# A change to a kernel

A Trainium2 kernel in raw Bass. Each change is traced through the code before it is run; then its result is given, and at the end why.

## The inputs

From the reference program:

~~~python
D_MODEL = 1024
BATCH = 1
SEQ = 512
DEPTH = 1
N_META = 16
POOL_WIDTH = D_MODEL // 2
POOL_WINDOWS = (2, 4, 8, 16)
POOL_GROUP = POOL_WIDTH // len(POOL_WINDOWS)
N_HEADS = 8
HEAD_DIM = 64
ATTN_WIDTH = N_HEADS * HEAD_DIM
Q_BLOCK = 128
RMS_EPS = 1e-6
IN_SIZES = (POOL_WIDTH, POOL_WIDTH, ATTN_WIDTH, ATTN_WIDTH, ATTN_WIDTH, ATTN_WIDTH, N_HEADS, D_MODEL, D_MODEL)
N_IN = 2 * POOL_WIDTH + 4 * ATTN_WIDTH + N_HEADS + 2 * D_MODEL
CHUNK = 64
TOKEN_BLOCK = 128
EPS = 1e-6
SB_HEADS = 8
SB_HEAD_DIM = 64
SB_WIDTH = SB_HEADS * SB_HEAD_DIM
MLA_HEADS = 8
MLA_NOPE_DIM = 64
MLA_ROPE_DIM = 32
MLA_QK_DIM = MLA_NOPE_DIM + MLA_ROPE_DIM
MLA_V_DIM = 64
MLA_Q_RANK = 384
MLA_KV_RANK = 256
MLA_WIDTH = MLA_HEADS * MLA_V_DIM
ROPE_THETA = 10000.0
MIX_WIDTH = SB_WIDTH + MLA_WIDTH
IN_SPLITS = (SB_WIDTH, 2 * SB_WIDTH, 3 * SB_WIDTH,
             3 * SB_WIDTH + MLA_Q_RANK,
             3 * SB_WIDTH + MLA_Q_RANK + MLA_KV_RANK)
PEER_HEADS = 8
PEER_N_KEYS = 128
def setup_inputs(seed=0):
    out = dict(first_inputs(seed))
    for name, value in second_inputs(seed + 1).items():
        if name != "x":
            out[name + "_2"] = value
    return out
def setup_inputs(seed=0):
    import zlib
    import numpy as np
    out = dict(_drawn_inputs(seed))
    spreads = {}
    factors = {'norm_g': 5.179,
     'attn_norm_2': 2.85,
     'cq_norm_2': 5.763,
     'ckv_norm_2': 3.749,
     'q_norm_2': 5.486,
     'k_norm_2': 6.265,
     'sb_out_norm_2': 5.436,
     'mla_out_norm_2': 5.411,
     'ffn_norm_2': 8.0,
     'peer_w_q_2': 5.318,
     'peer_sub_keys_2': 5.292,
     'peer_u_2': 5.856,
     'peer_v_2': 5.298}
    for name, (base, spread) in spreads.items():
        noise = np.random.default_rng([zlib.crc32(name.encode()), seed]).standard_normal(out[name].shape)
        drawn = base * np.exp(spread * noise) if base else spread * noise
        out[name] = __import__('jax').numpy.asarray(drawn.astype(out[name].dtype))
    for name, factor in factors.items():
        out[name] = (out[name] * factor).astype(out[name].dtype)
    return out
~~~

## The kernel

This version passes the check below. Parts that the changes do not touch are left out, as marked.

~~~python
from contextlib import ExitStack
from itertools import chain
import numpy as np
import concourse.bass as bass
from concourse import mybir
ALU = mybir.AluOpType
ACT = mybir.ActivationFunctionType
F32 = mybir.dt.float32
BF16 = mybir.dt.bfloat16
U32 = mybir.dt.uint32
I32 = mybir.dt.int32
U16 = mybir.dt.uint16
AX = mybir.AxisListType.X
P = 128
D = 1024
T = 512
NT = T // P
META = 16
L = META + T
KC = D // P
H = 8
HD = 64
CH = T // P
EPS = 1e-6
NEG = -1e30
BELOW = -3e38
CQ, CKV, ROPE = 384, 256, 32
LAT = CQ + CKV + ROPE
QK = 96
NK = 128
TOPK = 16
INV_FREQ = 1.0 / (np.float32(10000.0) ** (np.arange(ROPE // 2, dtype=np.float32) * np.float32(2.0 / ROPE)))
TWO_PI = 2 * np.pi
TP1 = 6.28125
TP2 = float(np.float32(np.round((TWO_PI - TP1) * 2**21) / 2**21))
TP3 = float(np.float32(TWO_PI - TP1 - TP2))
MAGIC = 1.5 * 2**23
G = 2
TG = NT // G
W = TG * P
LG = META + W
SLOTS = 5
SW = 2048
UNITS = 129
EARLY_BUFS = 6
DENSE_CHUNKS = TG * 8
EARLY_CHUNKS = 18
LAG = 2
EDGE = TOPK // 2
SUMS = TOPK + (TOPK - 1) * EDGE
HALF = NK // 2
PICK = 8
BUILDS = TG * P // PICK
def build(nc, a, out):
    ctx = ExitStack()
    with ctx:
        def sb(name, shape, dt=F32):
            return ctx.enter_context(nc.sbuf_tensor("sb_" + name, shape, dt))
        def sem(name):
            return ctx.enter_context(nc.semaphore(name))
        ident = sb("ident", [P, P])
        identb = sb("identb", [P, P], BF16)
        masks = sb("masks", [P, 3, P], BF16)
        ones = sb("ones", [P, 1])
        eps = sb("eps", [P, 1])
        eye8 = sb("eye8", [H, H])
        gains = sb("gains", [P, 64])
        gain_row = sb("gain_row", [P, D])
        qk_gain = sb("qk_gain", [P, 2, QK])
        stat = sb("stat", [P, 128])
        rstat = sb("rstat", [P, TG, 2, 2 * H])
        newton = sb("newton", [P, 2, 2 * H])
        pstat = sb("pstat", [P, 2, NT * H])
        negc = sb("negc", [H, L])
        freq = sb("freq", [P, ROPE // 2])
        trig = sb("trig", [P, 2, NT, ROPE // 2])
        angle = sb("angle", [P, 2, NT * ROPE // 2])
        posi = sb("posi", [P, NT], I32)
        posf = sb("posf", [P, NT])
        iota = sb("iota", [P, NK])
        utail = sb("utail", [P, CH, META])
        poolw = sb("poolw", [P, CH, P])
        f_w = sb("f_w", [P, KC, H])
        idx = sb("idx", [P, NT, H * TOPK], U32)
        soft = sb("soft", [P, NT, H * TOPK])
        coef = sb("coef", [P, NT, H * TOPK])
        wring = sb("wring", [P, SLOTS, SW])
        AW = nc.sbuf_bytes_remaining // 4
        arena = sb("arena", [P, AW])
        psum = ctx.enter_context(nc.psum_tensor("ps", [P, 8, 512], F32))
        def cut(at, *shape):
            n = int(np.prod(shape))
            assert at + n <= AW, (at, n, AW)
            v = arena[:, at:at + n]
            if len(shape) == 2:
                v = v.rearrange("p (a b) -> p a b", a=shape[0])
            elif len(shape) == 3:
                v = v.rearrange("p (a b c) -> p a b c", a=shape[0], b=shape[1])
            return v
        at = 0
        x1 = cut(at, TG, D); at += TG * D
        xn = cut(at, TG, D); at += TG * D
        keys_at = at
        sk, mk, sv, mv, mk_at = [], [], [], [], []
        for g in range(G):
            sk.append(cut(at, CH, W)); at += CH * W
            mk_at.append(at)
            mk.append(cut(at, H, W)); at += H * W
            sv.append(cut(at, TG, T)); at += TG * T
            mv.append(cut(at, TG, T)); at += TG * T
        first_at = keys_at + (at - keys_at) // 2
        kT = cut(first_at, CH, L)
        vtok = cut(first_at + CH * L, NT, T)
        vmeta = cut(first_at + CH * L + NT * T, T)
        assert CH * L + NT * T + T <= at - first_at
        skT_at = at
        skT = cut(at, 2 * H, P); at += 2 * H * P
        sc = cut(at, 2 * H, P); at += 2 * H * P
        spare2 = cut(at, 2, P)
        cand2 = cut(at, 2, SUMS); at += 2 * SUMS
        cand = cut(at, 2, SUMS)
        onehot = cut(at, 2 * TOPK, TOPK)
        at += 2 * TOPK * TOPK
        tops = cut(at, 4, TOPK); at += 4 * TOPK
        best = cut(at, 2, TOPK); at += 2 * TOPK
        topif = angle[:, 0, :].rearrange("p (a b) -> p a b", a=4)
        posf2 = angle[:, 1, :].rearrange("p (a b) -> p a b", a=2)
        digits = cut(at, 2, 2, TOPK); at += 4 * TOPK
        topi = cut(at, 2 * TOPK).bitcast(U16); at += 2 * TOPK
        posn = cut(at, TOPK).bitcast(U16); at += TOPK
        posab = cut(at, 2 * TOPK).bitcast(U16); at += 2 * TOPK
        tb = at
        hT = cut(tb, KC, LG)
        qT = cut(tb + KC * LG, CH, W)
        za = cut(tb + KC * LG + CH * W, CH, W)
        zp = cut(tb + KC * LG + 2 * CH * W, CH, W)
        gates_at = tb + KC * LG + 3 * CH * W
        gate = cut(gates_at, 2, KC, W)
        Pb = cut(gates_at + 2 * KC * W, 2, L)
        PT = cut(gates_at + 2 * KC * W + 2 * L, 2, 5, P)
        layer_end = gates_at + 2 * KC * W + 2 * L + 10 * P
        xs = cut(tb + KC * LG, TG, D)
        junk = cut(gates_at + 2 * KC * W, D)
        uT = cut(gates_at, CH, LG)
        win = cut(gates_at + CH * LG, 2, LG)
        lf = cut(gates_at + CH * LG + 2 * LG, 3, LG)
        xmeta = cut(gates_at + 3 * D, D)
        assert CH * LG + 5 * LG <= 3 * D
        x2T = cut(tb, KC, W)
        og = cut(tb, 2 * CH, W)
        sq = cut(tb + KC * W, CH, W)
        mq = cut(tb + KC * W + CH * W, H, W)
        scratch = tb + KC * W + CH * W + H * W
        xn2 = cut(tb + KC * LG, TG, D)
        cqt = cut(scratch, TG, LAT)
        latT = cut(scratch + TG * LAT, 10, P)
        rows_at = scratch + TG * LAT + 10 * P
        rows = [cut(rows_at + 2 * t * H * QK, 2, H, QK) for t in range(TG)]
        rtmp = cut(rows_at + 4 * H * QK, 4, H * (ROPE // 2))
        rsq = [[cut(tb + KC * W + CH * W, 2, H, QK), cut(mk_at[g] + 2 * W, 2, H, QK)] for g in range(G)]
        Pb2 = cut(scratch, 2, T)
        PT2 = cut(scratch + 2 * T, 2, 4, P)
        soft_z = cut(scratch + 4 * T, 2, T)
        relu_z = cut(scratch + 6 * T, T)
        osq = cut(scratch + 7 * T, 2, 2, P)
        njunk = cut(scratch + 4 * T, D)
        xnT = cut(scratch + 8 * T, KC, P)
# ... lines 168 to 172 left out
        after = tb + HALF * TG * P
# ... lines 174 to 182 left out
        KEYS = range(len(gathered), len(gathered) + 2 * (first_at - keys_at) // D)
        gathered += [cut(keys_at + n * D, D) for n in range(len(KEYS))]
        RING = range(len(gathered), len(gathered) + (SLOTS - 1) * SW // D)
# ... lines 186 to 188 left out
        SCORES = range(len(gathered), len(gathered) + SW // D)
        gathered += [wring[:, last_scores, e * D:(e + 1) * D] for e in range(SW // D)]
        OVER = range(len(gathered), len(gathered) + (HALF * TG * P) // D - TG - 1)
        gathered += [cut(tb + (TG + 1 + n) * D, D) for n in range(len(OVER))]
        NB = len(gathered)
# ... lines 194 to 230 left out
        def group(tag, bank, by):
            index[tag] = len(plan)
            plan.append((bank, by))
        turn = [0]
        def ring(tag, by):
            group(tag, turn[0] % 8, by)
            turn[0] += 1
        evac_sem = {"A": act_evac, "V": dve_evac}
        def evac_count(tag):
            n = index[tag]
            by = plan[n][1]
            return evac_sem[by], sum(b == by for _, b in plan[:n + 1])
        def wait_evac(eng, tag):
            s, n = evac_count(tag)
            eng.wait_ge(s, n)
        def wait_group(eng, tag):
            eng.wait_ge(dense_done, index[tag] + 1)
        def bank(tag):
            return psum[:, plan[index[tag]][0], :]
        def wait_bank(pe, tag):
            n = index[tag]
            before = [m for m in range(n) if plan[m][0] == plan[n][0]]
            if before:
                by = plan[before[-1]][1]
                pe.wait_ge(evac_sem[by], sum(b == by for _, b in plan[:before[-1] + 1]))
        GATES = [(s, c) for s in range(2) for c in range(KC // 2)]
# ... lines 257 to 290 left out
                    ring(f"x2T{g}{t}{j}", "V")
                ring(f"cq{g}{t}", "A")
                ring(f"ckv{g}{t}", "A")
            for c in range(2):
                ring(f"sq{g}{c}", "A")
            for t in range(TG):
                ring(f"cqT{g}{t}", "V")
                ring(f"ckvT{g}{t}", "V")
            for t in range(TG):
                for j in range(2):
                    ring(f"uq{g}{t}{j}", "A")
                for j in range(2):
                    ring(f"ukv{g}{t}{j}", "A")
            for name in ("sk", "sv"):
                for c in range(2):
                    ring(f"{name}{g}{c}", "A")
            for t in range(TG):
                for j in range(2):
                    for e in range(2):
                        ring(f"qkT{g}{t}{j}{e}", "A")
            if g == 0:
                for j in range(4):
                    ring(f"skT{j}", "A")
            dense_a[g] = sum(b == "A" for _, b in plan)
            dense_v[g] = sum(b == "V" for _, b in plan)
        PREP = [("xT", 0), ("xT", 1), ("q", 0), ("q", 1), ("s", 0), ("q", 2), ("s", 1), ("q", 3), ("s", 2), ("s", 3)]
        NP = len(PREP)
        PROJECT_AT = {2: (0, 1), 3: (2, 3)}
        PREP_AT = {5: (0, 1, 2), 6: (3, 4, 5), 7: (6, 7, 8)}
        w_in = a["w_in"][0]
        w_in2 = a["w_in_2"][0]
        def chunks(w):
            return w.rearrange("(c p) n -> p c n", p=P)
        U, Z, Q, K, V, ZA, F, G0, G1 = 0, 512, 1024, 1536, 2048, 2560, 3072, 3080, 4104
        units, where = [], {}
        def weight(name, src, step, free):
            where[name] = []
            for k in range(0, src.shape[1], step):
                hi = min(k + step, src.shape[1])
                where[name].append((len(units), k, hi))
                units.append((src[:, k:hi, :], free))
        def dense(tag):
            return dense_done, index[tag] + 1
        for g in range(G):
            for name, c0, tag in (("zp", Z, f"zp{g}1"), ("u", U, f"u{g}1" if g else "u03"),
                                  ("k", K, f"k{g}1" if g else "k03"), ("q", Q, f"q{g}1"),
                                  ("v", V, "vm" if g == 0 else f"v{g}1"), ("za", ZA, f"za{g}1")):
                weight(f"{name}{g}", chunks(w_in[:, c0:c0 + 512]), 4, dense(tag))
            for s, g0 in enumerate((G0, G1)):
                for j in range(2):
                    weight(f"g{g}{s}{j}", chunks(w_in[:, g0 + 512 * j:g0 + 512 * j + 512]), 4,
                           dense(f"g{g}{s}{2 * j + 1}"))
            weight(f"wup0{g}", chunks(a["w_up_pool"][0]), 2, dense(f"up1{g}3"))
            weight(f"wup1{g}", chunks(a["w_up_attn"][0]), 2, dense(f"up1{g}3"))
            weight(f"wout{g}", chunks(a["w_out"][0]), 2, dense(f"y{g}11"))
            weight(f"cqkv{g}", chunks(w_in2[:, 1536:2208]), 3, dense(f"ckv{g}1"))
            weight(f"sq{g}", chunks(w_in2[:, 0:512]), 4, dense(f"sq{g}1"))
            weight(f"uq{g}", chunks(a["w_uq_2"][0]), 2, dense(f"uq{g}11"))
            weight(f"ukv{g}", chunks(a["w_ukv_2"][0]), 2, dense(f"ukv{g}11"))
            weight(f"sk{g}", chunks(w_in2[:, 512:1024]), 4, dense(f"sk{g}1"))
            weight(f"sv{g}", chunks(w_in2[:, 1024:1536]), 4, dense(f"sv{g}1"))
            if g == 0:
                weight("subk", a["peer_sub_keys_2"][0].rearrange("c h n d -> n (c h) d"), 16, dense("skT3"))
            for t in range(TG * g, TG * g + TG):
                for kind in range(2):
                    weight(f"wo{kind}{t}", chunks(a["w_o_2"][0][512 * kind:512 * kind + 512]), 2,
                           (wo_done, 4 * t + 3 + kind))
                for j in range(4):
                    weight(f"pq{j}{t}", chunks(a["peer_w_q_2"][0][:, 512 * j:512 * j + 512]), 4,
                           (prep_mm, NP * t + PREP.index(("q", j)) + 1))
        assert len(units) == UNITS
        def slot(n):
            src = units[n][0]
            c, w = src.shape[1], src.shape[2]
            return wring[:, n % SLOTS, 0:c * w].rearrange("p (c w) -> p c w", c=c)
        def wk(name, k):
            n, k0 = [(n, k0) for n, k0, hi in where[name] if k0 <= k < hi][0]
            return slot(n)[:, k - k0, :]
        def wait_weight(pe, name, k):
            for n, k0, _ in where[name]:
                if k == k0:
                    pe.wait_ge(w_landed[n % SLOTS], 16 * (n // SLOTS + 1))
        ATT = [(i, h) for i in range(NT) for h in range(H)]
        NA = TG * H
        def wo_bank(i, n):
            return (7, 4, 5, 6)[n] if i % TG == TG - 1 else 7
        def scores_of(t):
            if t % TG == 0:
                return sc
            if t < TG:
                return x1.rearrange("p a b -> p (a b)").rearrange("p (a b) -> p a b", b=P)
            return wring[:, last_scores, :].rearrange("p (a b) -> p a b", b=P)
        def sums_of(t):
            b = (0, 2, 6, 4)[t]
            return psum[:, b:b + 2, :]
        def prep_ps(t, n):
            return psum[:, (0, 2, 1, 3)[n % 4] if t % TG == TG - 1 else 7, :]
        def meta_ps(n, i):
            if i < NT - 1:
                return psum[0:META, 4 + n % 2, 3 * P:4 * P]
            return psum[0:META, 2 * (n % 2) + 1, P:2 * P]
        CHUNKS = NT * H
        def head(kind, k, rows=range(TOPK)):
            return [(kind, k, j) for j in rows]
        V_FIRST, U_FIRST = DENSE_CHUNKS, (EARLY_CHUNKS + 1, EARLY_CHUNKS + 2)
        SHARED, V_SECOND = 18, 17
        U_SECOND = EARLY_CHUNKS + 9, EARLY_CHUNKS + 10
        BY_VECTOR = head("u", U_SECOND[0]) + head("v", SHARED, range(1, TOPK, 2)) + head("u", U_SECOND[1])
        BY_TENSOR = head("v", V_SECOND) + head("v", SHARED, range(0, TOPK, 2))
        def beside_first(b):
            return [("u", U_FIRST[b // TOPK], b % TOPK)] + ([("v", V_FIRST, b // 2)] if b % 2 else [])
        def vector_rows(b):
            return 2 if b % 4 == 3 else 1
        def tensor_rows(b):
            return 0 if b % 4 == 3 else 1
        def beside_second(b):
            v0 = sum(vector_rows(m) for m in range(b))
            t0 = sum(tensor_rows(m) for m in range(b))
            return BY_VECTOR[v0:v0 + vector_rows(b)] + BY_TENSOR[t0:t0 + tensor_rows(b)]
        WITH_TILES = range(EARLY_CHUNKS + 3, EARLY_CHUNKS + 9)
        ALL_VECTOR = range(SHARED + 1, SHARED + 1 + 2)
        LATER = [("u", k) for k in range(EARLY_CHUNKS + 11, CHUNKS)] + [("v", k) for k in ALL_VECTOR]
        LAST = range(ALL_VECTOR[-1] + 1, CHUNKS)
        order_of_dmas = [row for k in range(EARLY_CHUNKS) for row in head("u", k)]
        order_of_dmas += [("d", i, 0) for i in range(NK)] + head("u", EARLY_CHUNKS)
        order_of_dmas += [row for b in range(BUILDS) for row in beside_first(b)]
        order_of_dmas += [row for k in WITH_TILES for row in head("u", k)]
        order_of_dmas += [row for b in range(BUILDS) for row in beside_second(b)]
        order_of_dmas += [row for kind, k in LATER for row in head(kind, k)]
        order_of_dmas += [row for k in LAST for row in head("v", k)]
        place = {row: n for n, row in enumerate(order_of_dmas)}
        GATHERS = len(order_of_dmas)
        assert GATHERS == len(place) == CHUNKS * TOPK + (CHUNKS - DENSE_CHUNKS) * TOPK + NK
        LATE = EARLY_CHUNKS * TOPK
        ROWS = LATE + NK
        OPEN = place["v", LAST[0], 0]
        def on_vector(k, j):
            return k in ALL_VECTOR or k not in (V_FIRST, V_SECOND) and j % 2 == 1
        v_at, taken = {}, {False: 0, True: 0}
        for k in range(DENSE_CHUNKS, CHUNKS):
            for j in range(TOPK):
                v_at[k, j] = taken[on_vector(k, j)]
                taken[on_vector(k, j)] += 1
        tile_ring = list(RING)[:-2]
        row_ring = list(KEYS) + list(RING)[-2:]
        opening = list(KEYS) + list(range(4)) + list(RING)[-2:]
        turned = (OPEN - ROWS - len(opening)) % len(row_ring)
        last_ring = row_ring[turned:] + row_ring[:turned] + list(SCORES) + list(OVER) + tile_ring
        def buf(n):
            if n < LATE:
                return n % EARLY_BUFS
            if n < ROWS:
                return tile_ring[(n - LATE) % len(tile_ring)]
            if n < ROWS + len(opening):
                return opening[n - ROWS]
            if n < OPEN:
                return row_ring[(n - ROWS - len(opening)) % len(row_ring)]
            return last_ring[(n - OPEN) % len(last_ring)]
        uses, count_of, had, seen = {}, {}, {}, {}
        for n in range(GATHERS):
            b = buf(n)
            had[n] = seen.get(b)
            way = b, order_of_dmas[n][0] == "d"
            uses[way] = uses.get(way, 0) + 1
            count_of[n] = 16 * uses[way]
            seen[b] = n
        def wait_buffer(eng, n):
            b = buf(n)
            if had[n] is not None:
                kind, k, j = order_of_dmas[had[n]]
                if kind == "u":
                    eng.wait_ge(u_used, TOPK * k + j + 1)
                elif kind == "d":
                    eng.wait_ge(d_used, k + 1)
                else:
                    eng.wait_ge(vector_used if on_vector(k, j) else v_used, v_at[k, j] + 1)
            elif b in KEYS:
                eng.wait_ge(s2_done[0], NA * G)
                eng.wait_ge(s2_done[1], NA * G)
                eng.wait_ge(pv2_done, NA * G)
            elif b in RING:
                eng.wait_ge(prep_mm, NP * NT)
            elif b in SCORES:
                eng.wait_ge(prep_mm, NP * NT)
                eng.wait_ge(top_done, CHUNKS)
            elif b in OVER:
                eng.wait_ge(d_used, NK)
        block = ctx.enter_context(nc.Block())
        @block.sync
        def _(sp):
            for n, (src, _) in enumerate(units):
                if n >= SLOTS:
                    sp.wait_ge(*units[n - SLOTS][1])
                if n == 2:
                    sp.wait_ge(x_in, 16 * (TG + 1))
                sp.dma_start(slot(n), src).then_inc(w_landed[n % SLOTS], 16)
            table = a["peer_v_2"][0]
            for n in range(LATE, ROWS):
                i = n - LATE
                wait_buffer(sp, n)
                sp.dma_start(gathered[buf(n)], table[i * P:(i + 1) * P, :]).then_inc(tile_landed[buf(n)], 16)
            sp.wait_ge(x2_sent, 16 * TG)
            sp.wait_ge(d_used, NK)
            for t in range(TG):
                sp.dma_start(x2r[:, t, :], out[0, t * P:(t + 1) * P, :]).then_inc(x2_back, 16)
            for t in range(NT):
                sp.wait_ge(acc_read, t + 1)
                sp.dma_start(out[0, t * P:(t + 1) * P, :], ostage[:]).then_inc(out_sent, 16)
            sp.wait_ge(out_sent, 16 * NT)
        @block.gpsimd
        def _(gp):
            count = [0]
            def link(ins):
                count[0] += 1
                ins.then_inc(pool_chain, 1)
                gp.wait_ge(pool_chain, count[0])
            nc.gpsimd.memset(ones[:], 1.0)
            nc.gpsimd.memset(eps[:], EPS)
            nc.gpsimd.memset(eye8[:], 0.0)
            nc.gpsimd.memset(masks[:], 0.0)
            for j in range(ROPE // 2):
                nc.gpsimd.memset(freq[:, j:j + 1], float(INV_FREQ[j]))
            nc.gpsimd.memset(identb[:], 0.0)
            link(nc.gpsimd.memset(ident[:], 0.0))
            for m in (ident, identb):
                nc.gpsimd.affine_select(out=m[:], in_=m[:], compare_op=ALU.not_equal, fill=1.0, base=0,
                                        pattern=[[-1, P]], channel_multiplier=1)
            nc.gpsimd.affine_select(out=eye8[:], in_=eye8[:], compare_op=ALU.not_equal, fill=1.0, base=0,
                                    pattern=[[-1, H]], channel_multiplier=1)
            for m in range(2):
                nc.gpsimd.affine_select(out=masks[:, m, :], in_=masks[:, m, :], compare_op=ALU.is_ge, fill=NEG,
                                        base=-m, pattern=[[-1, P]], channel_multiplier=1)
            nc.gpsimd.iota(iota[:], [[1, NK]], base=0, channel_multiplier=0,
                           allow_small_or_imprecise_dtypes=True)
            link(nc.gpsimd.memset(masks[0:64, 2, 64:P], NEG))
            gp.sem_inc(consts, 1)
            def column(at, n, src):
                gp.dma_start(gains[:, at:at + n], src.rearrange("(c p) -> p c", p=P),
                             allow_slow_non_contiguous=True).then_inc(small_in, 16)
            gp.dma_start(f_w[:], chunks(w_in[:, F:F + H]), allow_slow_non_contiguous=True).then_inc(small_in, 16)
            gp.dma_start(gains[0:H, 40:41], a["b_forget"].rearrange("a h -> h a"),
# ... lines 532 to 556 left out
        SMALL = 16 * 13
        @block.scalar
        def _(act):
            done = [0]
            count = [0]
            def link(ins):
                count[0] += 1
                ins.then_inc(act_chain, 1)
                act.wait_ge(act_chain, count[0])
            def freed(ins, tag):
                done[0] += 1
                assert evac_count(tag) == (act_evac, done[0]), tag
                ins.then_inc(act_evac, 1)
            def root(dst, src, scale=1.0):
                link(nc.scalar.activation(dst, src, ACT.Ln, bias=eps[0:src.shape[0], :], scale=scale))
                return nc.scalar.activation(dst, dst, ACT.Exp, scale=-0.5)
            def load_x(g):
                for t in range(TG):
                    act.dma_start(xs[:, t, :], a["x"][0, (TG * g + t) * P:(TG * g + t + 1) * P, :])\
                        .then_inc(x_in, 16)
# ... lines 577 to 603 left out
                def pair(dst, c):
                    return dst[:, 2 * c:2 * c + 2, :]
                def halves(tag):
                    return bank(tag).rearrange("p (a b) -> p a b", a=2)
# ... lines 608 to 639 left out
                def copy_pT(n):
                    i = ATT[n][0]
                    act.wait_ge(pT_done, n + 1)
                    if n >= 2:
                        act.wait_ge(pv_done, n - 1)
                    w = (i + 1) * P
                    nc.scalar.copy(PT[:, n % 2, 0:i + 1, :],
                                   psum[:, 4 + n % 2, 0:w].rearrange("p (a b) -> p a b", b=P))
                    nc.scalar.copy(PT[0:META, n % 2, 4, :], meta_ps(n, i)).then_inc(pT_copied, 1)
# ... lines 649 to 774 left out
            def out_root(i):
                act.wait_ge(oms_done, i + 1)
                root(stat[:, 82:84], stat[:, 80:82], 1.0 / T).then_inc(out_rms, 1)
            def expert_norm(i):
                act.wait_ge(x2_added, 4 * i + 4)
                nc.scalar.activation(xn[:, i % TG, :], x1[:, i % TG, :], ACT.Square, scale=1 / 32,
                                     accum_out=stat[:, 84 + i:85 + i]).then_inc(p_ss, 1)
                act.wait_ge(p_ss, i + 1)
                root(stat[:, 88 + i:89 + i], stat[:, 84 + i:85 + i]).then_inc(p_rms, 1)
                if i < TG:
                    act.dma_start(out[0, i * P:(i + 1) * P, :], x1[:, i % TG, :]).then_inc(x2_sent, 16)
            def second_attention(g):
                first, end = NA * g, NA * g + NA
                def copy_pT2(p, kind):
                    i = ATT[p][0]
                    act.wait_ge(pT2_done[kind], p + 1)
                    if p:
                        act.wait_ge(pv2_done, p)
                    nc.scalar.copy(PT2[:, kind, 0:i + 1, :],
                                   psum[:, 4 + kind, 0:(i + 1) * P].rearrange("p (a b) -> p a b", b=P))\
                        .then_inc(pT2_copied[kind], 1)
# ... lines 796 to 805 left out
                def squares(q):
                    act.wait_ge(pv2_done, 2 * q + 2)
                    if q >= 2:
                        act.wait_ge(oss_done, q - 1)
                    nc.scalar.activation(osq[:, q % 2], psum[:, 6, 0:2 * P].rearrange("p (a b) -> p a b", a=2),
                                         ACT.Square).then_inc(osq_done, 1)
# ... lines 812 to 858 left out
            def exp_soft(k):
                t, c = divmod(k, H)
                cols = slice(c * TOPK, (c + 1) * TOPK)
                act.wait_ge(soft_in, k + 1)
                nc.scalar.activation(soft[:, t, cols], soft[:, t, cols], ACT.Exp,
                                     accum_out=pstat[:, 0, k:k + 1]).then_inc(soft_exp, 1)
            def gelu(k0, k1):
                t = k0 // H
                act.wait_ge(u_used, k1 * TOPK)
                cols = slice((k0 % H) * TOPK, (k0 % H + k1 - k0) * TOPK)
                nc.scalar.activation(coef[:, t, cols], coef[:, t, cols], ACT.Gelu).then_inc(gelu_done, k1 - k0)
# ... lines 870 to 892 left out
            def scaled(b):
                t, at_ = divmod(b % BUILDS * PICK, P)
                act.wait_ge(pick_ones, b + 1)
                for n in range(PICK):
                    last = nc.scalar.activation(pick_a[:, b % 2, n, :], pick_a[:, b % 2, n, :], ACT.Copy,
                                                scale=rank_t[:, 2 * TG + t, at_ + n:at_ + n + 1])
                last.then_inc(pick_scaled, 1)
            def spread(b):
                half, q = divmod(b, BUILDS)
                t, at_ = divmod(q * PICK, P)
                act.wait_ge(pick_used, b + 1)
                if half and q == 0:
                    act.wait_ge(d_used, HALF)
                nc.scalar.copy(dense_w[:, :, t, at_:at_ + PICK],
                               psum[:, 4 + b % 2, :].rearrange("p (s i) -> p i s", s=PICK)).then_inc(spread_done, 1)
# ... lines 908 to 911 left out
            nc.scalar.copy(rank_t[:, 2 * TG:3 * TG, :], psum[:, 5, 0:TG * P].rearrange("p (a b) -> p a b", b=P))\
                .then_inc(rank_copied, 1)
            for k in range(V_FIRST, EARLY_CHUNKS):
                exp_soft(k)
            gelu(V_FIRST, EARLY_CHUNKS)
            act.wait_ge(rank_copied, 2)
            beside = diagonals(V_FIRST)
            scaled(0)
            for b in range(BUILDS):
# ... lines 921 to 924 left out
                spread(b)
            for k in range(EARLY_CHUNKS, WITH_TILES[-1]):
                exp_soft(k)
                gelu(k, k + 1)
            beside = chain(diagonals(V_SECOND), diagonals(SHARED))
            scaled(BUILDS)
            for b in range(BUILDS):
# ... lines 932 to 935 left out
                spread(BUILDS + b)
            for k in range(WITH_TILES[-1], CHUNKS - 1):
                exp_soft(k)
                gelu(k, k + 1)
            for k in LAST:
                if k == LAST[2]:
                    exp_soft(CHUNKS - 1)
                    gelu(CHUNKS - 1, CHUNKS)
                for _ in diagonals(k):
                    pass
        @block.vector
        def _(dve):
            done = [0]
            count = [0]
            def link(ins):
                count[0] += 1
                ins.then_inc(dve_chain, 1)
                dve.wait_ge(dve_chain, count[0])
            def freed(ins, tag):
                done[0] += 1
                assert evac_count(tag) == (dve_evac, done[0]), tag
                ins.then_inc(dve_evac, 1)
            def refine(r, total, n=1):
                rows_, w = r.shape
                t0, t1 = newton[0:rows_, 0, 0:w], newton[0:rows_, 1, 0:w]
                link(nc.vector.scalar_tensor_tensor(t0, total, n * EPS, r, ALU.add, ALU.mult))
                link(nc.vector.scalar_tensor_tensor(t1, t0, -0.5 / n, r, ALU.mult, ALU.mult))
                link(nc.vector.scalar_tensor_tensor(r, t1, 1.5, r, ALU.add, ALU.mult))
# ... lines 964 to 1015 left out
                    last = nc.vector.max(best[:, h, 8:16], cand2[:, h, :])
                link(last)
                yield
                for h in range(2):
                    last = nc.vector.max_index(pn[:, h, 8:16], best[:, h, 8:16], cand2[:, h, :])
                link(last)
                cols = soft[:, t, 2 * j * TOPK:(2 * j + 2) * TOPK].rearrange("p (h r) -> p h r", h=2)
                nc.vector.tensor_tensor(cols, best[:], best[:, :, 0:1].to_broadcast([P, 2, TOPK]),
                                        ALU.subtract).then_inc(soft_in, 2)
                ab = posab.rearrange("p (a b) -> p a b", a=2)
                nc.vector.tensor_scalar(ab[:, 0, :], posn[:], 3, None, ALU.logical_shift_right)
                link(nc.vector.tensor_scalar(ab[:, 1, :], posn[:], EDGE - 1, None, ALU.bitwise_and))
                yield
                nc.vector.tensor_copy(topif.rearrange("p a b -> p (a b)"), topi[:])
                link(nc.vector.tensor_copy(posf2.rearrange("p a b -> p (a b)"), posab[:]))
                block_, column_ = [posf2[:, n, :].rearrange("p (h r) -> p h r", h=2) for n in range(2)]
                nc.vector.tensor_scalar(digits[:, :, 0, :], block_, 1.0, 0.0, ALU.subtract, ALU.max)
                link(nc.vector.scalar_tensor_tensor(digits[:, :, 1, :], block_, 1.0, block_, ALU.is_equal, ALU.mult))
                link(nc.vector.scalar_tensor_tensor(digits[:, :, 1, :], digits[:, :, 1, :], float(EDGE), column_, ALU.mult,
                                                    ALU.add))
                for h in range(2):
                    link(nc.vector.tensor_tensor(onehot[:], digits[:, h].rearrange("p a r -> p (a r)").unsqueeze(2)
                                                 .to_broadcast([P, 2 * TOPK, TOPK]),
                                                 iota[:, 0:TOPK].unsqueeze(1).to_broadcast([P, 2 * TOPK, TOPK]),
                                                 ALU.is_equal))
                    hot = onehot.rearrange("p (a r) b -> p a r b", a=2)
                    link(nc.vector.tensor_tensor(hot, hot, topif[:, 2 * h:2 * h + 2, :].unsqueeze(2)
                                                 .to_broadcast([P, 2, TOPK, TOPK]), ALU.mult))
                    yield
                    link(nc.vector.tensor_reduce(digits[:, h].rearrange("p a r -> p (a r)"), onehot[:], AX, ALU.add))
                link(nc.vector.scalar_tensor_tensor(digits[:, :, 0, :], digits[:, :, 0, :], float(NK), digits[:, :, 1, :],
                                                    ALU.mult, ALU.add))
                nc.vector.tensor_copy(idx[:, t, 2 * j * TOPK:(2 * j + 2) * TOPK].rearrange("p (h r) -> p h r", h=2),
                                      digits[:, :, 0, :]).then_inc(idx_ready, 2)
                topped[0] += 2
                yield
            def dots(k):
                t, c = divmod(k, H)
                for j in range(TOPK):
                    n = place["u", k, j]
                    s = c * TOPK + j
                    dve.wait_ge(landed[buf(n)], count_of[n])
                    nc.vector.tensor_tensor_reduce(out=gathered[buf(n)], in0=gathered[buf(n)],
                                                   in1=xn[:, t % TG, :], scale=1.0, scalar=0.0, op0=ALU.mult,
                                                   op1=ALU.add, accum_out=coef[:, t, s:s + 1]).then_inc(u_used, 1)
                    yield
            def weigh(k):
                t, c = divmod(k, H)
                cols = slice(c * TOPK, (c + 1) * TOPK)
                dve.wait_ge(soft_exp, k + 1)
                link(nc.vector.reciprocal(pstat[:, 1, k:k + 1], pstat[:, 0, k:k + 1]))
                dve.wait_ge(gelu_done, k + 1)
                nc.vector.scalar_tensor_tensor(coef[:, t, cols], coef[:, t, cols], pstat[:, 1, k:k + 1],
                                               soft[:, t, cols], ALU.mult, ALU.mult).then_inc(coef_done, 1)
            def rows_of_tile(t):
                return x2r[:, t, :] if t < TG else x1[:, t % TG, :]
            def added(k):
                t, c = divmod(k, H)
                for j in range(TOPK):
                    if not on_vector(k, j):
                        continue
                    n = place["v", k, j]
                    s = c * TOPK + j
                    dve.wait_ge(coef_done, k + 1)
                    dve.wait_ge(landed[buf(n)], count_of[n])
                    if v_at[k, j]:
                        dve.wait_ge(vector_used, v_at[k, j])
                    nc.vector.scalar_tensor_tensor(rows_of_tile(t), gathered[buf(n)], coef[:, t, s:s + 1],
                                                   rows_of_tile(t), ALU.mult, ALU.add).then_inc(vector_used, 1)
                    yield
            def finish(t):
                if t < TG:
                    dve.wait_ge(d_used, NK)
                    dve.wait_ge(x2_back, 16 * TG)
                else:
                    dve.wait_ge(v_used, sum(not on_vector(k, j) for k in range(DENSE_CHUNKS, H * t + H)
                                            for j in range(TOPK)))
                mine = sum(on_vector(k, j) for k in range(DENSE_CHUNKS, H * t + H) for j in range(TOPK))
                if t >= TG:
                    dve.wait_ge(vector_used, mine)
                if t:
                    dve.wait_ge(out_sent, 16 * t)
                rows_of = rows_of_tile(t)
                nc.vector.tensor_tensor(ostage[:], rows_of, sums_of(t).rearrange("p a b -> p (a b)"),
                                        ALU.add).then_inc(acc_read, 1)
            def experts():
                def tops_of(*ks):
                    for k in ks[::2]:
                        while k % H + 1 >= routed[k // H]:
                            yield
                        yield from prep_pair(k // 2)
                yield from tops_of(*range(H))
                yield from dots(0)
                for k in range(1, 1 + H // 2):
                    yield from tops_of(H + 2 * k - 2, H + 2 * k - 1)
                    yield from dots(k)
                for k in range(1 + H // 2, 2 * H):
                    yield from dots(k)
                for k in range(DENSE_CHUNKS, EARLY_CHUNKS, 2):
                    yield from tops_of(k, k + 1)
                    yield from dots(k)
                    yield from dots(k + 1)
                split()
                early_over[0] = True
                yield from tops_of(EARLY_CHUNKS, EARLY_CHUNKS + 1)
                while not dense_over[0]:
                    yield
                first_rows = dots(EARLY_CHUNKS)
                for _ in range(len(KEYS) + 4):
                    next(first_rows)
                yield from tops_of(EARLY_CHUNKS + 2, EARLY_CHUNKS + 3)
                for _ in first_rows:
                    pass
                beside = chain(*[dots(k) for k in U_FIRST])
                for b in range(BUILDS):
                    picks(b)
                    if b == 1:
                        for k in range(V_FIRST, EARLY_CHUNKS):
                            weigh(k)
                    next(beside)
                pieces = tops_of(*range(EARLY_CHUNKS + 4, 30))
                for k in WITH_TILES:
                    for j, _ in enumerate(dots(k)):
                        next(pieces, None)
                        if k == WITH_TILES[0] and j < 8:
                            next(pieces, None)
                        yield
                    weigh(k - LAG - 1)
                for _ in pieces:
                    yield
                beside = chain(dots(U_SECOND[0]), added(SHARED), dots(U_SECOND[1]))
                for b in range(BUILDS):
                    picks(BUILDS + b)
                    for _ in range(vector_rows(b)):
                        next(beside)
                for _ in beside:
                    pass
                pieces = tops_of(*range(30, CHUNKS))
                k_w = WITH_TILES[-1] - LAG
                for kind, k in LATER:
                    if kind == "u":
                        for _ in dots(k):
                            next(pieces, None)
                            yield
                        while k_w <= k - LAG:
                            weigh(k_w)
                            k_w += 1
                    else:
                        yield from added(k)
                for _ in pieces:
                    yield
                weigh(CHUNKS - 2)
                for k in LAST:
                    yield from added(k)
                    if k == LAST[2]:
                        weigh(CHUNKS - 1)
                    if k in (25, 26, 27):
                        finish(k - 25)
                finish(NT - 1)
            def split():
                dve.wait_ge(u_used, LATE)
                dve.wait_ge(idx_ready, EARLY_CHUNKS)
                both = idx[:, 0:TG, :].rearrange("p a b -> p (a b)")
                nc.vector.tensor_scalar(rank_u[:, 0, :], both, 7, None, ALU.logical_shift_right)
                link(nc.vector.tensor_scalar(rank_u[:, 1, :], both, NK - 1, None, ALU.bitwise_and))
                nc.vector.tensor_copy(rank[:], rank_u[:]).then_inc(rank_ready, 1)
            def picks(b):
                half, q = divmod(b, BUILDS)
                t, at_ = divmod(q * PICK, P)
                if b < 2:
                    dve.wait_ge(rank_copied, 2)
                else:
                    dve.wait_ge(pick_used, b - 1)
                first_, second_ = [rank_t[:, n * TG + t, at_:at_ + PICK].unsqueeze(2) for n in range(2)]
                nc.vector.tensor_tensor(pick_a[:, b % 2], first_.to_broadcast([P, PICK, HALF]),
                                        iota[:, HALF * half:HALF * (half + 1)].unsqueeze(1)
                                        .to_broadcast([P, PICK, HALF]), ALU.is_equal).then_inc(pick_ones, 1)
                nc.vector.tensor_tensor(pick_j[b % 2], second_.to_broadcast([P, PICK, NK]),
                                        iota[:].unsqueeze(1).to_broadcast([P, PICK, NK]), ALU.is_equal)\
                    .then_inc(pick_done, 1)
            stream = experts()
            def side(n):
                for _ in range(n):
                    next(stream, None)
            def first_norm(g):
                dve.wait_ge(x_in, 16 * (TG + 1) if g == 0 else 16 * (2 * TG + 1))
                dve.wait_ge(norm_rms, 1 if g == 0 else 3)
                refine(stat[:, 8 + TG * g:8 + TG * g + TG], stat[:, TG * g:TG * g + TG])
                for t in range(TG):
                    nc.vector.tensor_scalar(xs[:, t, :], xs[:, t, :], stat[:, 8 + TG * g + t:9 + TG * g + t], None,
                                            ALU.mult).then_inc(xn_done, 1)
                if g == 0:
                    dve.wait_ge(norm_rms, 2)
                    refine(stat[0:META, 12:13], stat[0:META, 4:5])
                    nc.vector.tensor_scalar(xmeta[0:META, :], xmeta[0:META, :], stat[0:META, 12:13], None, ALU.mult)\
                        .then_inc(xn_done, 1)
            def first_dense(g):
                dve.wait_ge(gain_in, 16)
                for c in (1, 3):
                    wait_group(dve, f"hT{g}{c}")
                    freed(nc.vector.tensor_tensor(hT[:, 2 * c:2 * c + 2, META:LG],
                                                  bank(f"hT{g}{c}").rearrange("p (a b) -> p a b", a=2),
                                                  gains[:, GN + 2 * c:GN + 2 * c + 2].unsqueeze(2)
                                                  .to_broadcast([P, 2, W]), ALU.mult), f"hT{g}{c}")
                if g == 0:
                    wait_group(dve, "hTm")
                    freed(nc.vector.tensor_tensor(hT[:, :, 0:META],
                                                  bank("hTm")[:, 0:P].rearrange("p (c m) -> p c m", c=KC),
                                                  gains[:, GN:GN + KC].unsqueeze(2).to_broadcast([P, KC, META]),
                                                  ALU.mult), "hTm")
                for c in range(2):
                    side(13 if g else 3)
                    dve.wait_ge(tanh_done, 4 * g + c + 1)
                    z = zp[:, 2 * c:2 * c + 2, :].rearrange("p a b -> p (a b)")
                    freed(nc.vector.scalar_tensor_tensor(z, z, 1.0, bank(f"zp{g}{c}"), ALU.add, ALU.mult), f"zp{g}{c}")
                side(10 if g else 20)
                if g:
                    nc.vector.tensor_copy(uT[:, :, 0:META], utail[:]).then_inc(pooled, 1)
                dve.wait_ge(small_in, SMALL)
                wait_group(dve, f"f{g}")
                lo = META if g else 0
                freed(nc.vector.tensor_scalar(lf[0:H, 0, lo:LG], bank(f"f{g}")[0:H, 0:LG - lo], gains[0:H, 40:41], None,
                                              ALU.add), f"f{g}")
                wait_evac(dve, f"f{g}")
                dve.sem_inc(decay_x, 1)
                wait_evac(dve, f"u{g}1" if g else "u03")
                if g == 0:
                    link(nc.vector.tensor_copy(utail[:], uT[:, :, W:LG]))
                    dve.sem_inc(pooled, 1)
                dve.wait_ge(pooled, (CH + 1) * g + 1)
                for c in range(CH):
                    src, left = uT[:, c, :], 0
                    for s in range(c + 1):
                        step = 1 << s
                        dst = win[:, s % 2, :]
                        left += step
                        link(nc.vector.tensor_tensor(dst[:, left:LG], src[:, left:LG], src[:, left - step:LG - step],
                                                     ALU.add))
                        src = dst
                    link(nc.vector.scalar_tensor_tensor(uT[:, c, META:LG], src[:, META:LG], 1.0 / (2 << c),
                                                        uT[:, c, META:LG], ALU.mult, ALU.subtract))
                    dve.sem_inc(pooled, 1)
                    side(3)
                dve.wait_ge(decay_ln, g + 1)
                lo = 0 if g == 0 else META
                link(nc.vector.tensor_scalar(lf[0:H, 0, lo:LG], lf[0:H, 0, lo:LG], 0.0, None, ALU.min))
                if g == 0:
                    nc.vector.tensor_tensor_scan(negc[:, 0:LG], lf[0:H, 1, :], lf[0:H, 0, :], 0.0, ALU.add,
                                                 ALU.subtract).then_inc(decay_done, 1)
                    link(nc.vector.tensor_scalar(gains[:, GP:GP + CH], gains[:, GP:GP + CH], 0.5, None, ALU.mult))
                    wait_group(dve, "vm")
                    freed(nc.vector.tensor_copy(vmeta[0:META, :], bank("vm")[0:META, :]), "vm")
                else:
                    nc.vector.tensor_tensor_scan(negc[:, LG:L], lf[0:H, 1, META:LG], lf[0:H, 0, META:LG],
                                                 negc[:, LG - 1:LG], ALU.add, ALU.subtract).then_inc(decay_done, 1)
                side(2 if g else 8)
                for c in range(2):
                    wait_group(dve, f"pm{g}{c}")
# ... lines 1274 to 1286 left out
                def normalise(n):
                    w = (ATT[n][0] + 1) * P + META
                    dve.wait_ge(exp_done, n + 1)
                    link(nc.vector.reciprocal(stat[:, 104 + n % 4:105 + n % 4], stat[:, 100 + n % 4:101 + n % 4]))
                    nc.vector.tensor_scalar(Pb[:, n % 2, 0:w], Pb[:, n % 2, 0:w], stat[:, 104 + n % 4:105 + n % 4],
                                            0.5, ALU.mult, ALU.mult).then_inc(norm_done, 1)
                def gated(n):
                    i, h = ATT[n]
                    dve.wait_ge(pv_done, n + 1)
                    cols = za[:, h // 2, (i % TG) * P:(i % TG + 1) * P]
                    nc.vector.tensor_tensor(cols, psum[:, 6, 0:P], cols, ALU.mult).then_inc(y_done, 1)
# ... lines 1298 to 1335 left out
                def x2T_evac(t):
                    for j in range(2):
                        tag = f"x2T{g}{t}{j}"
                        wait_group(dve, tag)
                        freed(nc.vector.tensor_tensor(x2T[:, 4 * j:4 * j + 4, t * P:(t + 1) * P],
                                                      bank(tag).rearrange("p (c t) -> p c t", c=4),
                                                      gains[:, GA2 + 4 * j:GA2 + 4 * j + 4].unsqueeze(2)
                                                      .to_broadcast([P, 4, P]), ALU.mult), tag)
# ... lines 1344 to 1389 left out
                def normal(t):
                    at = TG * g + t
                    dve.wait_ge(lat_rms, at + 1)
                    refine(stat[:, 40 + 2 * at:42 + 2 * at], stat[:, 32 + 2 * at:34 + 2 * at])
                    nc.vector.tensor_scalar(cqt[:, t, 0:CQ], cqt[:, t, 0:CQ], stat[:, 40 + 2 * at:41 + 2 * at], None,
                                            ALU.mult).then_inc(lat_norm, 1)
                    nc.vector.tensor_scalar(cqt[:, t, CQ:CQ + CKV], cqt[:, t, CQ:CQ + CKV],
                                            stat[:, 41 + 2 * at:42 + 2 * at], None, ALU.mult).then_inc(lat_norm, 1)
                def latents(t):
                    for tag, n, c0, gn in ((f"cqT{g}{t}", 3, 0, GC), (f"ckvT{g}{t}", 2, 3, GKV)):
                        wait_group(dve, tag)
                        c0 += 5 * (t % 2)
                        freed(nc.vector.tensor_tensor(latT[:, c0:c0 + n, :],
                                                      bank(tag)[:, 0:n * P].rearrange("p (c t) -> p c t", c=n),
                                                      gains[:, gn:gn + n].unsqueeze(2).to_broadcast([P, n, P]),
                                                      ALU.mult), tag)
# ... lines 1406 to 1445 left out
                def outputs(q):
                    i, h = ATT[2 * q]
                    dve.wait_ge(osq_done, q + 1)
                    for kind in range(2):
                        c = CH * kind + h // 2
                        nc.vector.tensor_scalar(og[:, c, (i % TG) * P:(i % TG + 1) * P],
                                                psum[:, 6, kind * P:(kind + 1) * P],
                                                gains[:, GSB + c:GSB + c + 1], None, ALU.mult).then_inc(og_done, 1)
                def mean_squares(i):
                    dve.wait_ge(oss_done, CH * (i + 1))
                    nc.vector.tensor_reduce(stat[:, 80:82], psum[:, 6, 2 * P:2 * P + 2 * CH]
                                            .rearrange("p (a b) -> p a b", a=2), AX, ALU.add).then_inc(oms_done, 1)
# ... lines 1458 to 1468 left out
                def prep_norm(i):
                    dve.wait_ge(p_rms, i + 1)
                    dve.wait_ge(grow_in, 16 if g == 0 else 48)
                    refine(stat[:, 88 + i:89 + i], stat[:, 84 + i:85 + i])
                    nc.vector.scalar_tensor_tensor(xn[:, i % TG, :], x1[:, i % TG, :], stat[:, 88 + i:89 + i],
                                                   gain_row[:], ALU.mult, ALU.mult).then_inc(p_xn, 1)
                def latent_max(p):
                    w = (ATT[p][0] + 1) * P
                    dve.wait_ge(s2_done[1], p + 1)
                    link(nc.vector.tensor_reduce(stat[:, 108:109], psum[:, 2 + p % 2, 0:w], AX, ALU.max, negate=True))
                    nc.vector.tensor_scalar(stat[:, 96 + p % 4:97 + p % 4], stat[:, 108:109], QK ** -0.5, None,
                                            ALU.mult).then_inc(ml_max, 1)
# ... lines 1481 to 1550 left out
        def _(pe):
            def mm(o, l, r, start, stop):
                return nc.tensor.matmul(o, l, r, start=start, stop=stop)
            def finished(ins):
                ins.then_inc(dense_done, 1)
# ... lines 1556 to 1764 left out
                def token_major(tag, name, t, lo, hi):
                    wait_bank(pe, tag)
                    for k in range(KC):
                        if t == 0 and lo == 0:
                            wait_weight(pe, name, k)
                        last = mm(bank(tag)[:, 0:hi - lo], x2T[:, k, t * P:(t + 1) * P], wk(name, k)[:, lo:hi],
                                  k == 0, k == KC - 1)
                    finished(last)
# ... lines 1773 to 1864 left out
                def sums(q):
                    pe.wait_ge(osq_done, q + 1)
                    pe.wait_ge(og_done, 2 * q + 2)
                    for kind in range(2):
                        at = 2 * P + CH * kind + q % CH
                        last = mm(psum[:, 6, at:at + 1], osq[:, q % 2, kind, :], ones[:], True, True)
                    last.then_inc(oss_done, 1)
# ... lines 1872 to 2013 left out
            for i in range(HALF):
                dense(i)
            beside = chain(weighted(V_SECOND), weighted(SHARED))
            for b in range(BUILDS):
                build(BUILDS + b)
# ... lines 2019 to 2027 left out
def kernel(**inputs):
# ... lines 2029 to 2034 left out
    for name, value in inputs.items():
        v = _np.ascontiguousarray(value)
        arrays[f"in_{name}"] = v
        aps[name] = nc.dram_tensor(f"in_{name}", v.shape, _mybir.dt.from_np(v.dtype), kind="ExternalInput").ap()
    out = nc.dram_tensor("out_0", (1, T, D), F32, kind="ExternalOutput").ap()
# ... lines 2040 to 2042 left out
~~~

## The check

Each version is built for the chip and then run in the instruction-level simulator with its race detector on. The run must end, and the outputs must be finite and agree with the reference within bounds. A version can fail by a data race, a semaphore race, a deadlock, NaN or inf, wrong values, a read of memory that it has not written, or a refusal by the build. The simulator fills memory that was never written with NaN and refuses most reads of bytes that still belong to an earlier tile.

## Change 1, to the kernel above

~~~diff
--- before.py
+++ after.py
@@ -44,7 +44,7 @@
 UNITS = 129
 EARLY_BUFS = 6
 DENSE_CHUNKS = TG * 8
-EARLY_CHUNKS = 18
+EARLY_CHUNKS = 20
 LAG = 2
 EDGE = TOPK // 2
 SUMS = TOPK + (TOPK - 1) * EDGE
@@ -408,7 +408,7 @@
             t0 = sum(tensor_rows(m) for m in range(b))
             return BY_VECTOR[v0:v0 + vector_rows(b)] + BY_TENSOR[t0:t0 + tensor_rows(b)]
         WITH_TILES = range(EARLY_CHUNKS + 3, EARLY_CHUNKS + 9)
-        ALL_VECTOR = range(SHARED + 1, SHARED + 1 + 2)
+        ALL_VECTOR = range(SHARED + 1, SHARED + 1 + 3)
         LATER = [("u", k) for k in range(EARLY_CHUNKS + 11, CHUNKS)] + [("v", k) for k in ALL_VECTOR]
         LAST = range(ALL_VECTOR[-1] + 1, CHUNKS)
         order_of_dmas = [row for k in range(EARLY_CHUNKS) for row in head("u", k)]
~~~

### Trace

1. Hunks in order.
   - `EARLY_CHUNKS = 20` (was 18). This moves `LATE`, `ROWS`, `U_FIRST`, `U_SECOND`, `WITH_TILES`, `LATER`, the gather order, `split()`'s waits, the `exp_soft`/`gelu` ranges and the `tops_of` ranges. It touches `idx`, `coef`, `soft`, the gather buffers, `idx_ready`, `u_used`, `landed`.
   - `ALL_VECTOR = range(19, 22)` (was 19 to 20). This moves `LAST`, `OPEN`, `on_vector` and `v_at`.

2. Constants by hand. `CHUNKS` = 32 and `DENSE_CHUNKS` = 16.
   - `U_FIRST` = (21, 22), `WITH_TILES` = 23..28, `U_SECOND` = (29, 30).
   - `LATER` = u 31, then v 19, 20, 21. `LAST` = 22..31.

3. Does the DMA order still cover every row once?
   - u: 0..19, then 20, 21, 22, 23..28, 29, 30, 31, so 32 heads.
   - v: 16, 17 and 18, 19..21, 22..31, so 16 heads.
   - With 128 tiles the sum is 512 + 256 + 128 = 896, as the assertion on `GATHERS` asks. The build gets past it.

4. Do the row counts beside the builds still match?
   - `BUILDS` = 2·128/8 = 32.
   - `BY_VECTOR` is 16 + 8 + 16 = 40 rows, and `vector_rows` sums to 24 + 16 = 40.
   - `BY_TENSOR` is 16 + 8 = 24, and `tensor_rows` sums to 24.
   - `beside_first` takes 32 u rows and 16 v rows.
   - All agree.

5. ScalarE's ranges. `gelu(16, 20)` takes tile 2, columns 0..63, after `u_used` reaches 320. Then `range(20, 28)`, `range(28, 31)` and chunk 31 at `LAST[2]` = 24 follow. Each chunk is met once.

6. VectorE's `weigh` calls. At build 1 come 16..19. In `WITH_TILES`, `weigh(k - 3)` gives 20..25. `k_w` starts at 26 and the only u entry of `LATER`, 31, runs 26..29. Then `weigh(CHUNKS - 2)` is 30 and `LAST` gives 31. None is skipped.

7. Now the selection that supplies `idx`. `prep_pair` writes `idx[:, t, ...]` and ends `.then_inc(idx_ready, 2)`. It is reached only through `tops_of`. The calls in program order are:
   - `tops_of(*range(H))`: 0..7, and 8..15 interleaved with the first dots.
   - `for k in range(DENSE_CHUNKS, EARLY_CHUNKS, 2)`: 16 and 17, then 18 and 19. `dots` follows each pair, so the early rows have their indices.
   - `tops_of(EARLY_CHUNKS, EARLY_CHUNKS + 1)`: 20, 21. `dots(20)` comes after it.
   - `tops_of(EARLY_CHUNKS + 2, EARLY_CHUNKS + 3)`: 22, 23. `U_FIRST` 21 and 22 are covered.
   - `pieces = tops_of(*range(EARLY_CHUNKS + 4, 30))`: 24..29, drained by `for _ in pieces` before the second builds.
   - `pieces = tops_of(*range(30, CHUNKS))`: 30, 31, created only after the second builds.

8. Question: which chunks do the second builds consume? `beside = chain(dots(U_SECOND[0]), added(SHARED), dots(U_SECOND[1]))` is `dots(29)`, `added(18)`, `dots(30)`. The literal 30 in both ranges did not move, while `U_SECOND[1]` rose from 28 to 30. In the earlier version 27 and 28 lay inside tops up to 29; now chunk 30 lies outside.

9. Run of the second builds. Builds 0 to 15 consume 16 + 4 = 20 vector rows: 16 of `dots(29)` and 4 of `added(18)`. By build 19 the total is 25, so the first row of `dots(30)` falls there, as row index 24. `dots(30)` issues `dve.wait_ge(landed[buf(n)], count_of[n])` for the gather of ("u", 30, 0). VectorE's instruction stream cannot pass that wait, and pair 15 (30, 31) stands behind it in the same stream.

10. Can that gather land without pair 15? The gather takes its row numbers from `idx[:, 3, ...]` for chunk 30, written only by `prep_pair(15)`. The gather issue lines of `gpsimd` are left out, so the exact form of its wait on `idx_ready` is not printed. If it waits for those indices, as the increment there exists to allow, `idx_ready` stands at 30 and never reaches 31: GpSimd waits on VectorE and VectorE waits on GpSimd. Without such a wait, it would read `idx` columns that nothing has written.

11. Remaining places. `dots(31)` comes before its own first `next(pieces, None)` as well, so the same shape recurs in `LATER`. `finish` at 25, 26, 27 still lies in `LAST`. The longer `LATE` only rotates `buf`, and `turned` is recomputed from `OPEN`, so no separate fault shows there.

12. Forecast: the cycle in steps 9 and 10 does not depend on timing, because both sides sit in fixed program order. It is met before any output row is stored. A read of unwritten indices is the lesser alternative, resting on unprinted lines. The run should stop in the second half of the builds with VectorE and GpSimd waiting on each other.

Verdict before the run: it deadlocks (chance of passing: 3 in 100).

### Result

The version deadlocked.

~~~text
DeadlockException: Deadlock detected!
simulate(): machine quiescent with 29 timeline(s) still parked — deadlock:
  core 0 I-10064: parked on SemWait { wait: SyncWait { sync_type: semaphore, id: 188, ant_name: Some("gathered9"), wait_mode: sem_ge_imm, wait_value: Some(272), wait_reg: None }, receive_overhead_ns: 7 }
  core 0 I-15595: parked on SemWait { wait: SyncWait { sync_type: semaphore, id: 230, ant_name: Some("pick_done"), wait_mode: sem_ge_imm, wait_value: Some(53), wait_reg: None }, receive_overhead_ns: 12 }
  core 0 I-2753: parked on SemWait { wait: SyncWait { sync_type: semaphore, id: 177, ant_name: Some("idx_ready"), wait_mode: sem_ge_imm, wait_value: Some(31), wait_reg: None }, receive_overhead_ns: 8 }
[cut]
~~~

## Trying a fix

Steps 8 to 10 found this: `gathered9` at 272 is ("u", 30, 0), the buffer's 17th row; `idx_ready` 31 needs pair 15; `pick_done` 53 follows build 19. The literal 30 stayed behind. Both ranges must shift with `EARLY_CHUNKS`, which also covers `dots(31)`. The list is cut.

~~~diff
--- before.py
+++ after.py
@@ -1134,5 +1134,5 @@
                             weigh(k)
                     next(beside)
-                pieces = tops_of(*range(EARLY_CHUNKS + 4, 30))
+                pieces = tops_of(*range(EARLY_CHUNKS + 4, EARLY_CHUNKS + 12))
                 for k in WITH_TILES:
                     for j, _ in enumerate(dots(k)):
@@ -1151,5 +1151,5 @@
                 for _ in beside:
                     pass
-                pieces = tops_of(*range(30, CHUNKS))
+                pieces = tops_of(*range(EARLY_CHUNKS + 12, CHUNKS))
                 k_w = WITH_TILES[-1] - LAG
                 for kind, k in LATER:
~~~

The first range now selects 24 to 31, four pairs as in the passing version, and is drained before the second builds; the second range is empty, which the generator accepts. Every chunk is selected once, before its dots. No buffer is added. The remaining risk is a left-out line with a chunk number fixed for `LAST` or `ALL_VECTOR`, or a later fault that this stop hid; the printed counts agree, so passing is likely. Chance of passing: 86 in 100.

The patched version passed the check.

The patched version passed, though it was not run on a chip. It cures the fault and keeps both constants. Given up is the selection of the last pair beside the u rows of `LATER`. "Both ranges must shift with `EARLY_CHUNKS`" is too strict: a literal bound of 32 gives the same ranges here. Naming the row of `gathered9` rests in part on the left-out start of `KEYS`. Neither hunk was tested alone.

## Why change 1 failed

The rule comes from the code's program order: a chunk's `prep_pair` has to stand before its first `dots` row in VectorE's stream, because only that pair raises the count for the chunk's gather. Before the change `U_SECOND` was (27, 28), inside the range up to 29. The Trainium skill's page on debugging hangs lists an unsatisfiable set of semaphore waits as a cause, so a chip would hang too.

The trace in hindsight. The forecast was right. Steps 8 and 9 decided it, and both hold.

Step 12's aside that no output row is yet stored is too broad: `expert_norm` has by then sent the first `TG` tiles of `x1` to `out`, and only the final rows from `ostage` are still to come.

Step 10 left open whether the gather waits on `idx_ready`, since its issue lines are left out; the parked wait settles that in favour of the deadlock. The second place, named in step 11, is mended in the patched version, where chunk 31 is selected before the second builds. The pass also shows no failure in the simulator from the new `ALL_VECTOR` and buffer order.

To carry over. When a constant that shifts chunk numbers changes, list for each consumer in an in-order engine stream which call produces its indices, and check that literal range bounds written for the old value still put that call first.
